# A change to a kernel

A Trainium2 kernel in raw Bass. Each change is traced through the code before it is run; then its result is given, and at the end why.

## The inputs

From the reference program:

~~~python
D_MODEL = 1024
BATCH = 1
SEQ = 256
DEPTH = 2
CHUNK = 64
HEAD_DIM = 64
N_Q_HEADS = D_MODEL // HEAD_DIM
GQA_GROUP = 8
N_KV_HEADS = N_Q_HEADS // GQA_GROUP
WINDOW = 128
WIN_CHUNKS = WINDOW // CHUNK
ROPE_THETA = 10000.0
CONV_CHANNELS = D_MODEL
CONV_WIDTH = 31
D_FF = 2816
FFN_CONV_WIDTH = 3
EPS = 1e-5
NEG_INF = -1e30
ATTN_W = N_Q_HEADS * HEAD_DIM
KV_W = N_KV_HEADS * HEAD_DIM
IN_PROJ = ATTN_W + 2 * KV_W + 2 * CONV_CHANNELS + 2 * D_MODEL
SPLITS = (ATTN_W, ATTN_W + KV_W, ATTN_W + 2 * KV_W, ATTN_W + 2 * KV_W + 2 * CONV_CHANNELS)
kernel_name = 'hybrid_swa_sink_conformer_conv_convffn'
_drawn_inputs = setup_inputs
def setup_inputs(seed: int = 0) -> dict:
    key = jax.random.key(seed)
    ks = jax.random.split(key, 20)
    f32 = jnp.float32
    def nrm(k, shape, scale):
        return jax.random.normal(k, shape, f32) * scale
    x = jax.random.normal(ks[0], (BATCH, SEQ, D_MODEL), f32)
    stream_offset = jax.random.randint(ks[1], (BATCH,), 0, 64, dtype=jnp.int32) * CHUNK
    positions = stream_offset[:, None] + jnp.arange(SEQ, dtype=jnp.int32)[None, :]
    return {
        'x': x,
        'positions': positions,
        'attn_norm_g': 1.0 + nrm(ks[2], (DEPTH, D_MODEL), 0.02),
        'w_in': nrm(ks[3], (DEPTH, D_MODEL, IN_PROJ), D_MODEL ** -0.5),
        'attn_sinks': nrm(ks[4], (DEPTH, N_Q_HEADS), 0.5),
        'w_attn_o': nrm(ks[5], (DEPTH, ATTN_W, D_MODEL), ATTN_W ** -0.5),
        'conv_dw_w': nrm(ks[6], (DEPTH, CONV_WIDTH, CONV_CHANNELS), CONV_WIDTH ** -0.5),
        'conv_dw_b': nrm(ks[7], (DEPTH, CONV_CHANNELS), 0.02),
        'conv_ln_g': 1.0 + nrm(ks[8], (DEPTH, CONV_CHANNELS), 0.02),
        'conv_ln_b': nrm(ks[9], (DEPTH, CONV_CHANNELS), 0.02),
        'w_conv_o': nrm(ks[10], (DEPTH, CONV_CHANNELS, D_MODEL), CONV_CHANNELS ** -0.5),
        'w_out': nrm(ks[11], (DEPTH, D_MODEL, D_MODEL), D_MODEL ** -0.5),
        'ffn_norm_g': 1.0 + nrm(ks[12], (DEPTH, D_MODEL), 0.02),
        'w_ffn_up': nrm(ks[13], (DEPTH, D_MODEL, 2 * D_FF), D_MODEL ** -0.5),
        'ffn_dw_w': nrm(ks[14], (DEPTH, FFN_CONV_WIDTH, 2 * D_FF), FFN_CONV_WIDTH ** -0.5),
        'ffn_dw_b': nrm(ks[15], (DEPTH, 2 * D_FF), 0.02),
        'w_ffn_down': nrm(ks[16], (DEPTH, D_FF, D_MODEL), D_FF ** -0.5),
        'final_norm_g': 1.0 + nrm(ks[17], (D_MODEL,), 0.02),
    }
def setup_inputs(seed=0):
    import zlib
    import numpy as np
    out = dict(_drawn_inputs(seed))
    spreads = {}
    factors = {'attn_norm_g': 4.548,
     'attn_sinks': 8.0,
     'conv_dw_b': 2.673,
     'conv_ln_g': 4.945,
     'conv_ln_b': 5.633,
     'ffn_norm_g': 2.891,
     'ffn_dw_b': 2.8,
     'final_norm_g': 2.871}
    for name, (base, spread) in spreads.items():
        noise = np.random.default_rng([zlib.crc32(name.encode()), seed]).standard_normal(out[name].shape)
        drawn = base * np.exp(spread * noise) if base else spread * noise
        out[name] = __import__('jax').numpy.asarray(drawn.astype(out[name].dtype))
    for name, factor in factors.items():
        out[name] = (out[name] * factor).astype(out[name].dtype)
    return out
~~~

## The kernel

This version passes the check below. Parts that the changes do not touch are left out, as marked.

~~~python
import concourse.bass as bass
from concourse import mybir
from contextlib import ExitStack
DEPTH, D_MODEL, SEQ = 2, 1024, 256
CHUNK, HEAD_DIM, N_HEADS, N_KV = 64, 64, 16, 2
CONV_WIDTH, D_FF = 31, 2816
THETA, EPS = 10000.0, 1e-5
P = 128
NT = D_MODEL // P
T = SEQ
FT = D_FF // P
N_CHUNKS = SEQ // CHUNK
N_PAIRS = N_HEADS // 2
GROUPS = N_CHUNKS * N_KV
# ... lines 15 to 29 left out
DOWN_BANKS, DOWN_PAIRS = (2, 0, 1, 2, 0, 1, 2, 1), (0, 0, 0, 1, 1, 2, 2, 3)
# ... lines 31 to 39 left out
CONV_PAIRS, POOL_TILE, LAST_TILE = ((0, 1), (3, 4), (5, 6)), 2, 7
# ... lines 41 to 61 left out
def hybrid_encoder(nc, x_in, pos_in, const_in, par_in, gf_in, w_in, y_out):
# ... lines 63 to 65 left out
    with ctx:
        def sb(name, shape, dt=f32):
            return ctx.enter_context(nc.sbuf_tensor(name, shape, dt))
        def pb(name):
            return ctx.enter_context(nc.psum_tensor(name, [P, 2, T], f32))
        def sem(name):
            return ctx.enter_context(nc.semaphore(name))
        raw = [sb(f"raw{s}", [P, UNIT]) for s in range(RING)]
        whi = [sb(f"whi{s}", [P, UNIT], f32r) for s in range(RING)]
        wlo = [sb(f"wlo{s}", [P, UNIT], f32r) for s in range(RING)]
        x = sb("x", [P, NT, T])
        h_both, o_both = sb("h_both", [P, NT, 2, T], f32r), sb("o_both", [P, NT, 2, T], f32r)
        hh, hl = h_both[:, :, 0, :], h_both[:, :, 1, :]
        oh, ol = o_both[:, :, 0, :], o_both[:, :, 1, :]
# ... lines 80 to 86 stand in the diff
        upad = sb("upad", [P, NT, CONV_WIDTH - 1 + T])
        cv = sb("cv", [P, NT, T])
        gate = sb("gate", [P, 2, NT, T])
        qk = sb("qk", [P, 4096])
# ... lines 91 to 94 left out
        y_rows = qk[:, 0:2048].rearrange("p (b t) -> p b t", b=4)
        two_sums = qk[:, 2048:2560].rearrange("p (a t) -> p a t", a=2)
        products = [qk[:, 2560 + 512 * b:3072 + 512 * b].rearrange("p (a t) -> p a t", a=2) for b in range(PRODUCT_BUFFERS)]
        kvraw = sb("kvraw", [P, 2, T])
        kr = sb("kr", [P, N_KV, T])
        vwin = sb("vwin", [P, N_CHUNKS, P])
        probs = [sb(f"probs{i}", [P, GROUP_PAIRS, P]) for i in range(2)]
        probsT = [sb(f"probsT{i}", [P, GROUP_PAIRS, P]) for i in range(2)]
        top = sb("top", [P, GROUPS, GROUP_PAIRS, 2])
        less_top = sb("less_top", [P, GROUPS, GROUP_PAIRS, 2])
        mass = sb("mass", [P, GROUPS, GROUP_PAIRS, 2])
        whole, rstd = sb("whole", [P, GROUPS, GROUP_PAIRS]), sb("rstd", [P, T])
        rope_a = gate[:, 1, 4:6, :]
# ... lines 108 to 113 stand in the diff
        mean_parts = kvraw[:, 0, :]
        four = ctx.enter_context(nc.psum_tensor("four", [P, 4, 2, T], f32))
        pu = [four[:, s, :, :] for s in range(RING)]
        ps = [pb(f"ps{i}") for i in range(2)]
        pt, po, pc = pb("pt"), four[:, 3, :, :], pb("pc")
        banks = [four[:, 2:4, :, :], four[:, 0:2, :, :]]
        sums, lows = [pair[:, :, 0, :] for pair in banks], [pair[:, :, 1, :] for pair in banks]
        low_copies = [kr, kvraw]
# ... lines 122 to 124 left out
        down_rows = [four_rows[n] for n in (2, 0, 3, 1)]
        up, parts = [ps[0], ps[1]], [pt, pc]
        x_rows = gate[:, 0, :, :].rearrange("p n t -> p (n t)").rearrange("p (a c) -> p a c", a=2)
        gains = gate[:, 1, 0:4, :].rearrange("p (b n) t -> p b (n t)", b=2)
        square_rows = [tile[:, :, :].rearrange("p a t -> p (a t)") for tile in (kvraw, kr, vwin, probs[0])]
        row_sums, row_parts = sb("row_sums", [P, 4]), sb("row_parts", [P, 2])
        row_logs, row_roots = sb("row_logs", [P, 2]), sb("row_roots", [P, 2])
        angles = ps[0][:, 0, :]
        swish = [pt, pc]
        fold = [h32[:, n, :] for n in range(2)]
        outputs = po[:, 0, :].rearrange("p (b t) -> p b t", b=GROUP_PAIRS)
        raw_in = [sem(f"raw_in{s}") for s in range(RING)]
        piece_in = [[sem(f"piece_in{s}_{p}") for p in range(PIECES)] for s in range(RING)]
        hi_ready = [sem(f"hi_ready{s}") for s in range(RING)]
        lo_ready = [sem(f"lo_ready{s}") for s in range(RING)]
        unit_done = [sem(f"unit_done{s}") for s in range(RING)]
        x_in_s = [sem(f"x_in{p}") for p in range(NT // 2)]
        c_in, matrices_in, pos_s, gf_in_s = sem("const_in"), sem("matrices_in"), sem("pos_in"), sem("gf_in")
        par_in_s = [sem(f"par_in{l}") for l in range(DEPTH)]
        x_copied, folded = sem("x_copied"), sem("folded")
        squares_added = sem("squares_added")
        copied, x_kept, glu_scaled, abs_ready = sem("copied"), sem("x_kept"), sem("glu_scaled"), sem("abs_ready")
        first_added, half_low = sem("first_added"), sem("half_low")
        setup, table, act_table = sem("setup"), sem("table"), sem("act_table")
        par_ready, pad_zero = sem("par_ready"), sem("pad_zero")
        quarters_done, quarters_kept = sem("quarters_done"), sem("quarters_kept")
        up_low, up_sum = sem("up_low"), sem("up_sum")
        x_moved, rows_turned, rows_added = sem("x_moved"), sem("rows_turned"), sem("rows_added")
        row_sum, row_part, row_log, row_root = sem("row_sum"), sem("row_part"), sem("row_log"), sem("row_root")
        y_gained, y_last = sem("y_gained"), sem("y_last")
        sq_ready, stat_done, ln_done, rstd_ready = sem("sq_ready"), sem("stat_done"), sem("ln_done"), sem("rstd_ready")
        h32_ready, hh_ready, hl_ready, x_ready = sem("h32_ready"), sem("hh_ready"), sem("hl_ready"), sem("x_ready")
        glu_tanh, u_ready, conv_step = sem("glu_tanh"), sem("u_ready"), sem("conv_step")
        tap_products, products_added, pool_conv = sem("tap_products"), sem("products_added"), sem("pool_conv")
        kv_raw, rot_done, rope_ab, rope_done = sem("kv_raw"), sem("rot_done"), sem("rope_ab"), sem("rope_done")
        vt_done, v_ready = sem("vt_done"), sem("v_ready")
        s_done, mx_step, exp_done, den_step, p_ready = sem("s_done"), sem("mx_step"), sem("exp_done"), sem("den_step"), sem("p_ready")
        tr_done, pt_ready, pv_done, oh_ready, ol_ready = sem("tr_done"), sem("pt_ready"), sem("pv_done"), sem("oh_ready"), sem("ol_ready")
        xc_ready, t_ready, silu_ready, uh_ready, ul_ready = sem("xc_ready"), sem("t_ready"), sem("silu_ready"), sem("uh_ready"), sem("ul_ready")
        gate_ready, m_step = sem("gate_ready"), sem("m_step")
        rest_added, down_done, up_ready, f_conv0, f_tap, f_silu, f_ready, fh_ready, fl_ready = [
            sem(n) for n in ("rest_added", "down_done", "up_ready", "f_conv0", "f_tap", "f_silu", "f_ready", "fh_ready", "fl_ready")]
        y_ready, y_out_s = sem("y_ready"), sem("y_out")
# ... lines 168 to 195 left out
        def _(sp):
            def load_unit(s, at):
                sp.dma_start(raw[s][:, :], w_in[at, :, :].rearrange("a p n -> p (a n)")).then_inc(raw_in[s], 16)
            def load_pieces(s, first, last):
                at = slice(first * PIECE, last * PIECE)
                sp.dma_start(raw[s][:, at], w_in[s:s + 1, :, at].rearrange("a p n -> p (a n)")).then_inc(piece_in[s][first], 16)
            def load_x(first, last):
                at = slice(2 * first, 2 * last)
                sp.dma_start(x[:, at, :], x_in[:, at, :]).then_inc(x_in_s[first], 16)
# ... lines 205 to 212 left out
            sp.dma_start(pos_i, pos_in.partition_broadcast(P)).then_inc(pos_s, 16)
            load_pieces(2, 0, 4)
            sp.wait_ge(lo_ready[0], PIECES)
            load_unit(0, slice(RING, RING + 1))
            sp.dma_start(par_all[:, 0:NPAR], par_in[:, 0:NPAR]).then_inc(par_in_s[0], 16)
            sp.dma_start(const[:, NEARLY:], const_in[:, NEARLY:]).then_inc(matrices_in, 16)
            for r in range(1, DEPTH * USES):
                for s in range(RING):
# ... lines 221 to 233 stand in the diff
                pool.wait_ge(hi_ready[s], hi_count(n))
                nc.gpsimd.tensor_tensor(wlo[s][:, :], raw[s][:, :], whi[s][:, :].bitcast(f32), ALU.subtract).then_inc(lo_ready[s], 1)
            def split_low_in_halves():
                pool.wait_ge(hi_ready[0], hi_count(1))
                for at, ready in ((slice(0, UNIT // 2), half_low), (slice(UNIT // 2, UNIT), lo_ready[0])):
                    nc.gpsimd.tensor_tensor(wlo[0][:, at], raw[0][:, at], whi[0][:, at].bitcast(f32), ALU.subtract).then_inc(ready, 1)
            def add_products(l, n):
# ... lines 241 to 243 left out
                nc.gpsimd.tensor_tensor(two_sums, two_sums, products[n % PRODUCT_BUFFERS], ALU.add).then_inc(products_added, 1)
            def end_products(l):
                n = PRODUCTS - 2
                pool.wait_ge(products_added, l * ADDITIONS + n)
                nc.gpsimd.tensor_tensor(two_sums[:, 0, :], two_sums[:, 0, :], two_sums[:, 1, :], ALU.add).then_inc(products_added, 1)
                pool.wait_ge(tap_products, l * PRODUCTS + n + 2)
                pool.wait_ge(products_added, l * ADDITIONS + n + 1)
                nc.gpsimd.tensor_tensor(cv[:, POOL_TILE, :], two_sums[:, 0, :], products[n % PRODUCT_BUFFERS][:, 0, :], ALU.add).then_inc(pool_conv, 1)
            for s in range(RING):
                for p in range(PIECES):
                    at = slice(p * PIECE, (p + 1) * PIECE)
                    pool.wait_ge(hi_ready[s], p + 1)
                    nc.gpsimd.tensor_tensor(wlo[s][:, at], raw[s][:, at], whi[s][:, at].bitcast(f32), ALU.subtract).then_inc(lo_ready[s], 1)
# ... lines 257 to 274 left out
        def _(act):
            A = nc.scalar.activation
            act.dma_start(const[:, 0:NEARLY], const_in[:, 0:NEARLY]).then_inc(c_in, 16)
            def split_high(l, s, n):
                act.wait_ge(raw_in[s], (l * USES + n) * 16)
                act.wait_ge(unit_done[s], l * USES + n)
                A(whi[s][:, :], raw[s][:, :], ACT.Copy).then_inc(hi_ready[s], 1)
# ... lines 282 to 291 left out
            def tap_product(l, n):
# ... lines 293 to 300 left out
                for k in range(2 * n, min(2 * n + 2, TAPS)):
                    src, w = upad[:, POOL_TILE, k:k + T], par_all[:, at + k:at + k + 1]
# ... lines 303 to 307 left out
            def high_piece(s, p):
                at = slice(p * PIECE, (p + 1) * PIECE)
                act.wait_ge(piece_in[s][PIECE_LOADS[s][p]], 16)
                A(whi[s][:, at], raw[s][:, at], ACT.Copy).then_inc(hi_ready[s], 1)
            def load_roots():
                act.preload_act_table_set("natural_log_exp_and_others")
            def inverse_root(bank, stats, roots, out):
                act.wait_ge(stat_done, stats)
                A(bank, bank, ACT.Ln, bias=const[:, C_EPS:C_EPS + 1]).then_inc(ln_done, 1)
                act.wait_ge(ln_done, roots)
                A(out, bank, ACT.Exp, scale=-0.5).then_inc(rstd_ready, 1)
            def keep_quarters(bank, n):
                act.wait_ge(quarters_done, n)
                A(mean_parts, bank, ACT.Copy).then_inc(quarters_kept, 1)
# ... lines 322 to 326 left out
            def high_pair(high, ready, before, p, src):
                act.wait_ge(h32_ready, before + 2 * p + 2)
                A(high[:, 2 * p:2 * p + 2, :], src, ACT.Copy).then_inc(ready, 1)
            def square(p):
                A(po[:, :, :] if p == 0 else sq[:, 2 * p:2 * p + 2, :], x[:, 2 * p:2 * p + 2, :], ACT.Square).then_inc(sq_ready, 1)
# ... lines 332 to 356 left out
            for l in range(DEPTH):
                par = par_all[:, l * NPAR:(l + 1) * NPAR]
                for i in range(NT):
# ... lines 360 to 366 left out
                    A(kvraw[:, i % 2, :], pu[u % RING][:, 1, :], ACT.Tanh, scale=0.5).then_inc(glu_tanh, 1)
# ... lines 368 to 446 left out
                for i in range(NT):
# ... lines 448 to 461 left out
                    A(gate[:, :, i, :], pu[u % RING][:, :, :], ACT.Tanh, scale=0.5).then_inc(gate_ready, 1)
# ... lines 463 to 485 left out
                def keep_low(i, u):
                    act.wait_ge(unit_done[u % RING], finished(l, u))
                    A(low_copies[i % 2][:, :, :], lows[i % 2], ACT.Copy).then_inc(up_low, 1)
                for i in range(4):
# ... lines 490 to 492 left out
                    A(hh[:, 2 * i:2 * i + 2, :], co_out[i], ACT.Copy, scale=0.5).then_inc(hh_ready, 1)
# ... lines 494 to 496 left out
                for i in range(4):
                    act.wait_ge(x_ready, l * 8 + i + 1)
                    y = co_out[i]
                    A(ps[0][:, :, :] if i == 0 else sq[:, 2 * i:2 * i + 2, :], y, ACT.Square).then_inc(sq_ready, 1)
# ... lines 501 to 516 left out
                def hidden_high(i):
                    act.wait_ge(f_ready, k0 + i + 1)
                    A(f_both[i][:, 0, :], parts[i % 2][:, 1, :], ACT.Copy).then_inc(fh_ready, 1)
# ... lines 520 to 530 left out
                def next_input(p):
                    act.wait_ge(x_ready, l * 8 + 4 + p + 1)
                    A(po[:, :, :] if p == 0 else sq[:, 2 * p:2 * p + 2, :], down[p][:, :, :], ACT.Square).then_inc(sq_ready, 1)
# ... lines 534 to 556 left out
            for n, b in enumerate((0, 2, 1, 3)):
# ... lines 558 to 562 left out
                A(square_rows[b], down_rows[b], ACT.Square, accum_out=row_sums[:, b:b + 1]).then_inc(row_sum, 1)
                act.wait_ge(row_sum, n + 1)
                part, log, root = [tile[:, token_tile:token_tile + 1] for tile in (row_parts, row_logs, row_roots)]
                if b % 2 == 0:
                    A(part, row_sums[:, b:b + 1], ACT.Identity, scale=1.0 / D_MODEL, bias=const[:, C_EPS:C_EPS + 1]).then_inc(row_part, 1)
                else:
                    act.wait_ge(row_part, token_tile + 1)
                    A(log, row_sums[:, b:b + 1], ACT.Ln, scale=1.0 / D_MODEL, bias=part).then_inc(row_log, 1)
                    act.wait_ge(row_log, token_tile + 1)
# ... lines 572 to 580 stand in the diff
            V.memset(vwin[CHUNK:P, 0, :], 0.0).then_inc(setup, 1)
            done = [0]
            def step(instruction):
                done[0] += 1
                instruction.then_inc(table, 1)
                dve.wait_ge(table, done[0])
            def angle_turns(scale, turns):
                step(V.tensor_scalar(turns, ang, 1.0 / sum(pi_parts(scale)), ROUNDING, ALU.mult, ALU.add))
# ... lines 589 to 599 left out
            def normalise(l):
                dve.wait_ge(rstd_ready, l * 3 + 1)
                def low(p):
                    dve.wait_ge(hh_ready, l * 8 + p + 1)
                    V.tensor_tensor(hl[:, 2 * p:2 * p + 2, :], down[p][:, :, :],
                                    hh[:, 2 * p:2 * p + 2, :].bitcast(f32), ALU.subtract).then_inc(hl_ready, 1)
                scale_glu(l, 0)
                scale_glu(l, 1)
                for p in range(NT // 2):
                    if l > 0:
                        dve.wait_ge(x_kept, (l - 1) * 4 + p + 1)
                    for t in (2 * p, 2 * p + 1):
                        gain = const[:, C_GAIN + l * NT + t:C_GAIN + l * NT + t + 1]
                        V.scalar_tensor_tensor(down[p][:, t % 2, :], down[p][:, t % 2, :], gain, rstd[:, :],
                                               ALU.mult, ALU.mult).then_inc(h32_ready, 1)
# ... lines 615 to 619 left out
            def scale_glu(l, i):
                dve.wait_ge(unit_done[i], finished(l, U_GLU + i))
                V.tensor_tensor(pu[i][:, :, :], pu[i][:, :, :], rstd[:, :].unsqueeze(1).to_broadcast([P, 2, T]),
                                ALU.mult).then_inc(glu_scaled, 1)
            def glu(l, i):
                u = U_GLU + i
                dve.wait_ge(glu_tanh, l * NT + i + 1)
                V.scalar_tensor_tensor(upad[:, i, CONV_WIDTH - 1:], kvraw[:, i % 2, :], 1.0, pu[u % RING][:, 0, :],
                                       ALU.add, ALU.mult).then_inc(u_ready, 1)
# ... lines 629 to 643 stand in the diff
                V.tensor_copy(down[p][:, :, :], x[:, 2 * p:2 * p + 2, :]).then_inc(copied, 1)
                dve.wait_ge(copied, p + 1)
                gained_low(0, p)
            add_squares_of(0, 1)
# ... lines 648 to 650 left out
            step(V.tensor_copy(pu[2][:, 0, :], pos_i))
# ... lines 652 to 655 left out
            for l in range(DEPTH):
                par = par_all[:, l * NPAR:(l + 1) * NPAR]
                normalise(l)
                def conv(first, last):
                    for n in range(first, last):
                        pair = n // TAPS
                        for j in range(2):
# ... lines 663 to 667 left out
                            if k == TAPS:
                                dve.wait_ge(conv_step, l * 2 * CONV_STEPS + 2 * n + j)
                                V.tensor_tensor(cv[:, t, :], pc[:, 0, :], cv[:, t, :], ALU.add).then_inc(conv_step, 1)
# ... lines 671 to 677 left out
                            if begins and k == 0:
                                V.tensor_scalar(sums, upad[:, t, 0:T], w, par[:, PA_CB + t:PA_CB + t + 1], ALU.mult, ALU.add).then_inc(conv_step, 1)
                            elif begins:
                                V.tensor_scalar(sums, upad[:, t, k:k + T], w, None, ALU.mult).then_inc(conv_step, 1)
                            else:
                                out = cv[:, t, :] if ends else sums
                                V.scalar_tensor_tensor(out, upad[:, t, k:k + T], w, sums, ALU.mult, ALU.add).then_inc(conv_step, 1)
# ... lines 685 to 702 left out
                def rotate(n, src, tiles, scale, outs):
# ... lines 704 to 709 left out
                    V.scalar_tensor_tensor(a, src, scale, c, ALU.mult, ALU.mult).then_inc(rope_ab, 1)
                    V.tensor_tensor(b, b, s, ALU.mult).then_inc(rope_ab, 1)
# ... lines 712 to 715 left out
                def maxima(n):
                    keys = CHUNK if n % N_CHUNKS == 0 else P
                    scores = ps[n % 2][:, :, :].rearrange("p a (b t) -> p (a b) t", t=P)[:, :, 0:keys]
                    first = (l * GROUPS + n) * 3
                    dve.wait_ge(s_done, l * GROUPS + n + 1)
                    V.tensor_reduce(top[:, n, :, 0], scores, AX.X, ALU.max).then_inc(mx_step, 1)
                    dve.wait_ge(mx_step, first + 1)
                    V.tensor_reduce(less_top[:, n, :, 0], top[:, n, :, :], AX.X, ALU.max, negate=True).then_inc(mx_step, 1)
                    dve.wait_ge(mx_step, first + 2)
                    V.tensor_reduce(mass[:, n, :, 0], less_top[:, n, :, :], AX.X, ALU.add).then_inc(mx_step, 1)
# ... lines 726 to 737 left out
                def denominators(n):
                    keys = CHUNK if n % N_CHUNKS == 0 else P
                    first = (l * GROUPS + n) * 2
                    dve.wait_ge(exp_done, l * GROUPS + n + 1)
                    V.tensor_reduce(whole[:, n, :], mass[:, n, :, :], AX.X, ALU.add).then_inc(den_step, 1)
                    dve.wait_ge(den_step, first + 1)
# ... lines 744 to 746 left out
                def low_of_o(n):
# ... lines 748 to 750 left out
                    V.tensor_tensor(ol[at], outputs, oh[at].bitcast(f32), ALU.subtract).then_inc(ol_ready, 1)
# ... lines 752 to 773 left out
                def merge_attention(i):
# ... lines 775 to 778 left out
                    V.scalar_tensor_tensor(g0, g0, 1.0, pu[u % RING][:, :, :], ALU.add, ALU.mult).then_inc(m_step, 1)
                assert step_now == CONV_STEPS
                dve.wait_ge(stat_done, l * 4 + 2)
                for p in range(NT // 2):
                    c2 = cv[:, 2 * p:2 * p + 2, :]
                    V.tensor_tensor(c2, c2, ps[0][:, 0, :].unsqueeze(1).to_broadcast([P, 2, T]), ALU.subtract).then_inc(xc_ready, 1)
                for p in (1, 2):
# ... lines 786 to 788 left out
                    V.tensor_tensor(pc[:, :, :], sq[:, 2 * p:2 * p + 2, :], pc[:, :, :], ALU.add).then_inc(squares_added, 1)
                dve.wait_ge(sq_ready, l * 12 + 8)
                dve.wait_ge(squares_added, l * 5 + 2)
                V.tensor_tensor(fold[0], sq[:, 7, :], pc[:, 1, :], ALU.add).then_inc(squares_added, 1)
                V.tensor_tensor(pc[:, 0, :], sq[:, 6, :], pc[:, 0, :], ALU.add).then_inc(squares_added, 1)
                dve.wait_ge(squares_added, l * 5 + 4)
                V.tensor_tensor(fold[1], fold[0], pc[:, 0, :], ALU.add).then_inc(squares_added, 1)
# ... lines 796 to 798 left out
                for p in range(NT // 2):
                    c2 = cv[:, 2 * p:2 * p + 2, :]
                    dve.wait_ge(xc_ready, l * 4 + p + 1)
                    V.tensor_tensor(c2, c2, ps[1][:, 1, :].unsqueeze(1).to_broadcast([P, 2, T]), ALU.mult).then_inc(t_ready, 1)
                for p in range(NT // 2):
# ... lines 804 to 806 left out
                    V.tensor_tensor(ul[:, 2 * p:2 * p + 2, :], swish[p % 2][:, :, :], uh[:, 2 * p:2 * p + 2, :].bitcast(f32),
                                    ALU.subtract).then_inc(ul_ready, 1)
# ... lines 809 to 812 left out
                for i in range(4):
                    y = co_out[i]
                    if i < WIDE:
                        dve.wait_ge(up_low, copied_low(l, i))
                        V.tensor_tensor(y, y, low_copies[i % 2][:, :, :], ALU.add).then_inc(up_sum, 1)
# ... lines 818 to 821 left out
                    V.scalar_tensor_tensor(y, gate[:, 1, 2 * i:2 * i + 2, :], 1.0, y, ALU.add, ALU.mult).then_inc(m_step, 1)
                    dve.wait_ge(m_step, l * 12 + 4 + 2 * i + 1)
                    V.tensor_tensor(y, y, gate[:, 0, 2 * i:2 * i + 2, :], ALU.add).then_inc(m_step, 1)
                    dve.wait_ge(hh_ready, l * 8 + 4 + i + 1)
                    V.scalar_tensor_tensor(hl[:, 2 * i:2 * i + 2, :], y, 0.5, hh[:, 2 * i:2 * i + 2, :].bitcast(f32),
                                           ALU.mult, ALU.subtract).then_inc(hl_ready, 1)
                def input_low(i):
                    y = co_out[i]
                    dve.wait_ge(uh_ready, l * 12 + 8 + i + 1)
                    for t in (2 * i, 2 * i + 1):
                        last = V.scalar_tensor_tensor(ul[:, t, :], y[:, t % 2, :], par[:, PA_FG + t:PA_FG + t + 1],
                                                      uh[:, t, :].bitcast(f32), ALU.mult, ALU.subtract)
                    last.then_inc(ul_ready, 1)
# ... lines 835 to 845 stand in the diff
                    u = U_OUT + i
                    dve.wait_ge(unit_done[u % RING], finished(l, u))
                    x2 = x[:, 2 * i:2 * i + 2, :]
                    y = co_out[i]
                    if i < WIDE:
                        V.tensor_tensor(x2, lows[i % 2], x2, ALU.add).then_inc(rest_added, 1)
                        dve.wait_ge(rest_added, l * (WIDE + NT) + i + 1)
                    V.tensor_tensor(y, y, x2, ALU.add).then_inc(x_ready, 1)
                    if i >= 2:
                        add_squares(i - 1)
                    if i == 3:
# ... lines 857 to 864 stand in the diff
                k0 = l * FT
                def scale_up(i):
                    ab, total = i % 2, sums[i % 2]
                    dve.wait_ge(up_low, copied_low(l, WIDE + i))
                    V.tensor_tensor(total, total, low_copies[ab][:, :, :], ALU.add).then_inc(up_sum, 1)
                    dve.wait_ge(up_sum, copied_low(l, WIDE + i))
                    V.tensor_tensor(up[ab][:, :, :], total, rstd[:, :].unsqueeze(1).to_broadcast([P, 2, T]),
                                    ALU.mult).then_inc(up_ready, 1)
                def older_taps(i):
                    k, ab = k0 + i, i % 2
                    for m in range(4):
# ... lines 876 to 883 left out
                        V.scalar_tensor_tensor(acc, up[ab][:, half, 0:T - shift], par[:, col:col + 1], acc,
                                               ALU.mult, ALU.add).then_inc(f_tap, 1)
                def hidden_product(i):
                    dve.wait_ge(f_tap, (k0 + i) * 4 + 4)
                    dve.wait_ge(f_silu, k0 + i + 1)
                    V.tensor_tensor(parts[i % 2][:, 1, :], parts[i % 2][:, 0, :], fbuf[:, i % 2, 1, :], ALU.mult).then_inc(f_ready, 1)
                def hidden_low(i):
                    dve.wait_ge(fh_ready, k0 + i + 1)
                    V.tensor_tensor(f_both[i][:, 1, :], parts[i % 2][:, 1, :], f_both[i][:, 0, :].bitcast(f32),
                                    ALU.subtract).then_inc(fl_ready, 1)
# ... lines 894 to 902 left out
                if l < DEPTH - 1:
# ... lines 904 to 906 left out
                    for m in range(NT):
                        bank, rest = four[:, DOWN_BANKS[m], :, :], fbuf[:, m % 2, 0, :]
# ... lines 909 to 912 left out
                        V.tensor_tensor(rest, bank[:, 1, :], x[:, m, :], ALU.add).then_inc(rest_added, 1)
# ... lines 914 to 926 left out
            def normalised(b):
                dve.wait_ge(row_root, b // 2 + 1)
                V.scalar_tensor_tensor(y_rows[:, b, :], down_rows[b], row_roots[:, b // 2:b // 2 + 1], gains[:, b % 2, :],
                                       ALU.mult, ALU.mult).then_inc(y_ready, 1)
# ... lines 931 to 934 left out
                last = V.transpose(rows, blocks)
            last.then_inc(rows_turned, 1)
            dve.wait_ge(rows_turned, 1)
            for n, b in enumerate((0, 2, 1)):
# ... lines 939 to 949 stand in the diff
            def product(out, s, block, hi, lo, start, stop, accumulate=False):
                w = slice(block * P, block * P + P)
                MM(out, whi[s][:, w], hi, start=start, stop=False, skip_group_check=accumulate)
                MM(out, whi[s][:, w], lo, start=False, stop=False, skip_group_check=accumulate)
                return MM(out, wlo[s][:, w], hi, start=False, stop=stop, skip_group_check=accumulate)
            def unit(s, into, uses_before, hi, lo, ready=None, between={}):
                pe.wait_ge(hi_ready[s], hi_count(uses_before))
                pe.wait_ge(lo_ready[s], lo_count(s, uses_before))
                for m in range(2):
                    for k in range(NT):
                        if (m, k) in between:
                            between[m, k]()
                        if ready is not None and m == 0 and k % 2 == 0:
                            ready(k // 2)
                        last = product(pu[into][:, m, :], s, 2 * k + m, hi[:, k, :], lo[:, k, :], k == 0, k == NT - 1)
                last.then_inc(unit_done[s], 1)
# ... lines 966 to 972 stand in the diff
                pe.wait_ge(sem, value)
                for t in tiles:
                    rows = slice(QUARTER * (t % 4), QUARTER * (t % 4) + QUARTER)
                    last = MM(bank[rows, :], quarter[:, :], src[:, t, :], start=(t < 4), stop=True, skip_group_check=True)
                if last_tiles:
# ... lines 978 to 984 stand in the diff
            def paired_unit(s, hi, lo, before, sums):
                for p in range(NT // 2):
                    before(p)
                    for k in (2 * p, 2 * p + 1):
                        for m in range(2):
                            last = product(pu[s][:, m, :], s, 2 * k + m, hi[:, k, :], lo[:, k, :], k == 0 and m == 0, k == NT - 1, True)
# ... lines 991 to 994 left out
            def unit_by_parts(s, hi, lo, hi_part, lo_part, then=None):
                for p in range(NT // 2):
# ... lines 997 to 1003 left out
                    for k, m in places:
                        w = slice((2 * k + m) * P, (2 * k + m + 1) * P)
                        MM(pu[s][:, m, :], whi[s][:, w], lo[:, k, :], start=False, stop=False, skip_group_check=True)
                    pe.wait_ge(lo_ready[s], p + 1)
                    for k, m in places:
                        w = slice((2 * k + m) * P, (2 * k + m + 1) * P)
                        last = MM(pu[s][:, m, :], wlo[s][:, w], hi[:, k, :], start=False, stop=(k == NT - 1), skip_group_check=True)
                    if p == 2 and then is not None:
# ... lines 1012 to 1018 stand in the diff
                    if u >= RING:
                        pe.wait_ge(*result_read(l, u - RING))
                    unit(u % RING, u % RING, uses(l, u), hi, lo, ready, between)
# ... lines 1022 to 1032 left out
                def scores(n):
# ... lines 1034 to 1037 left out
                    for j in range(GROUP_PAIRS):
                        for m in (n, n + 1):
                            c = m % N_CHUNKS
                            keys, queries = slice(max(c - 1, 0) * CHUNK, (c + 1) * CHUNK), slice(CHUNK * c, CHUNK * c + CHUNK)
                            bank = ps[m % 2][:, :, :].rearrange("p a (b t) -> p (a b) t", t=P)
# ... lines 1043 to 1047 left out
                def transpose_probs(n):
# ... lines 1049 to 1052 left out
                    bank = pt[:, :, :].rearrange("p a (b t) -> p (a b) t", t=P)
# ... lines 1054 to 1069 left out
                def squared(n):
                    return sq_ready, l * 12 + n
                h_ready = parts_ready(hh_ready, l * 8, hl_ready, l * 8)
                def unscaled_parts(p):
# ... lines 1074 to 1081 stand in the diff
                    pe.wait_ge(table, 7)
                    unit_by_parts(U_GLU + 2, uh, ul, uh_ready, ul_ready)
                else:
                    pe.wait_ge(x_ready, (l - 1) * 8 + 7)
# ... lines 1086 to 1111 left out
                nc.tensor.transpose(windows[0:CHUNK, 0, :], kvraw[:, 1, 0:CHUNK], ident).then_inc(vt_done, 1)
# ... lines 1113 to 1149 left out
                sum_quarters(ps[0][:, 1, :], cv, range(0, 4), False, *convolved(1))
                sum_quarters(ps[0][:, 1, :], cv, range(4, 8), True, *convolved(3))
                group_half(0, 1)
                add_quarters(ps[0][:, 0, :], l * 1 + 1, True, True)
# ... lines 1154 to 1160 stand in the diff
                u_parts = parts_ready(uh_ready, l * 12 + 4, ul_ready, l * 12 + 4)
                merged = parts_ready(hh_ready, l * 8 + 4, hl_ready, l * 8 + 4)
                scaled = parts_ready(uh_ready, l * 12 + 8, ul_ready, l * 12 + 8)
                def high_products(u, to, both, ks, m):
                    for k in ks:
                        w = slice((2 * k + m) * P, (2 * k + m + 1) * P)
                        MM(to[:, m, :, :].rearrange("p a t -> p (a t)"), whi[u % RING][:, w], both[:, k, :, :].rearrange("p a t -> p (a t)"),
                           start=(k == 0), stop=False, skip_group_check=True)
# ... lines 1169 to 1198 left out
                for first, both, hi, lo, ready in ((U_CO, u_both, uh, ul, u_parts), (U_OUT, h_both, hh, hl, merged)):
                    for i in range(4):
                        pe.wait_ge(*pair_read(l, first + i))
                        if i == 0:
                            wide_in_pairs(first, banks[0], both, ready)
                        elif i < WIDE:
                            wide_unit(first + i, banks[i % 2], both)
                        else:
# ... lines 1207 to 1214 stand in the diff
                    pe.wait_ge(up_ready, l * FT + i - 1)
                    wide_unit(U_FFN + i, banks[i % 2], u_both)
                def down_columns(d):
                    u = U_FFN + FT + d
# ... lines 1219 to 1221 left out
                    for m in sorted({m for m, _ in places}):
                        bank = DOWN_BANKS[m]
# ... lines 1224 to 1345 left out
~~~

## The check

Each version is built for the chip and then run in the instruction-level simulator with its race detector on. The run must end, and the outputs must be finite and agree with the reference within bounds. A version can fail by a data race, a semaphore race, a deadlock, NaN or inf, wrong values, a read of memory that it has not written, or a refusal by the build. The simulator fills memory that was never written with NaN and refuses most reads of bytes that still belong to an earlier tile.

## Change 1, to the kernel above

~~~diff
--- before.py
+++ after.py
@@ -80,7 +80,8 @@
         u_both = sb("u_both", [P, NT, 2, T], f32r)
         uh, ul = u_both[:, :, 0, :], u_both[:, :, 1, :]
         const = sb("const", [P, NCONST])
-        ones = sb("ones", [P, P])
+        ones_r = sb("ones", [P, P], f32r)
+        ones = ones_r[:, :].bitcast(f32)
         quarter = sb("quarter", [P, QUARTER])
         par_all = sb("par_all", [P, DEPTH * NPAR])
         cos, sin = sb("cos", [P, T]), sb("sin", [P, T])
@@ -108,6 +109,7 @@
         f_both = [both[:, n, :, :] for both in (o_both, h_both) for n in range(NT)]
         f_more = sb("f_more", [P, 4, 2, T], f32r)
         f_both += [both[:, n, :, :] for both, n in [(f_more, n) for n in range(4)] + [(u_both, 6), (u_both, 7)]]
+        totals = f_more[:, 0, :, :]
         f_rows = [tile.rearrange("p a t -> p (a t)") for tile in f_both]
         pos_i, turns = probs[0][:, 0:2, :].bitcast(i32), probsT[0][:, 2:4, :]
         ang, aabs = gate[:, 0, 0, :], gate[:, 0, 1, :]
@@ -221,13 +223,13 @@
                     if (r, s) != (1, 0):
                         sp.wait_ge(lo_ready[s], lo_count(s, r - 1))
                         load_unit(s, slice(r * RING + s, r * RING + s + 1))
-            for b in range(3):
-                sp.wait_ge(y_ready, b + 1)
+            for n, b in enumerate((0, 1, 3)):
+                sp.wait_ge(y_ready, n + 1)
                 sp.dma_start(y_out[:, b, :], y_rows[:, b, :]).then_inc(y_out_s, 16)
             sp.wait_ge(y_out_s, 16 * 4)
         @block.gpsimd
         def _(pool):
-            nc.gpsimd.memset(ones[:, :], 1.0 / D_MODEL).then_inc(setup, 1)
+            nc.gpsimd.memset(ones_r[:, :], 1.0 / D_MODEL).then_inc(setup, 1)
             nc.gpsimd.memset(quarter[:, :], 1.0 / QUARTER).then_inc(setup, 1)
             nc.gpsimd.memset(upad[:, :, 0:CONV_WIDTH - 1], 0.0).then_inc(pad_zero, 1)
             def split_low(s, n):
@@ -572,9 +574,9 @@
                     A(root, log, ACT.Exp, scale=-0.5).then_inc(row_root, 1)
             act.wait_ge(row_root, 2)
             act.wait_ge(y_gained, 1)
-            A(y_rows[:, 3, :], down_rows[3], ACT.Copy, scale=row_roots[:, 1:2]).then_inc(y_last, 1)
+            A(y_rows[:, 2, :], down_rows[2], ACT.Copy, scale=row_roots[:, 1:2]).then_inc(y_last, 1)
             act.wait_ge(y_last, 1)
-            act.dma_start(y_out[:, 3, :], y_rows[:, 3, :]).then_inc(y_out_s, 16)
+            act.dma_start(y_out[:, 2, :], y_rows[:, 2, :]).then_inc(y_out_s, 16)
         @block.vector
         def _(dve):
             V = nc.vector
@@ -629,15 +631,18 @@
             def add_squares_of(l, p):
                 dve.wait_ge(sq_ready, l * 12 + p + 1)
                 if p > 1:
-                    dve.wait_ge(first_added, l * 5 + 1)
+                    dve.wait_ge(first_added, l * 6 + 1)
                 V.tensor_tensor(po[:, :, :], sq[:, 2 * p:2 * p + 2, :], po[:, :, :], ALU.add).then_inc(first_added, 1)
             def fold_first_squares(l):
                 dve.wait_ge(sq_ready, l * 12 + 4)
-                dve.wait_ge(first_added, l * 5 + 2)
+                dve.wait_ge(first_added, l * 6 + 2)
                 V.tensor_tensor(fold[0], sq[:, 7, :], po[:, 1, :], ALU.add).then_inc(first_added, 1)
                 V.tensor_tensor(po[:, 0, :], sq[:, 6, :], po[:, 0, :], ALU.add).then_inc(first_added, 1)
-                dve.wait_ge(first_added, l * 5 + 4)
-                V.tensor_tensor(fold[1], fold[0], po[:, 0, :], ALU.add).then_inc(first_added, 1)
+                dve.wait_ge(first_added, l * 6 + 4)
+                V.tensor_tensor(totals[:, 0, :], fold[0], po[:, 0, :], ALU.add)
+                V.tensor_tensor(po[:, 0, :], fold[0], po[:, 0, :], ALU.add).then_inc(first_added, 1)
+                dve.wait_ge(first_added, l * 6 + 5)
+                V.tensor_tensor(totals[:, 1, :], po[:, 0, :], totals[:, 0, :].bitcast(f32), ALU.subtract).then_inc(first_added, 1)
             dve.wait_ge(c_in, 16)
             for p in range(NT // 2):
                 dve.wait_ge(x_in_s[min(p, 2)], 16)
@@ -835,11 +840,11 @@
                 def add_squares(i):
                     dve.wait_ge(sq_ready, l * 12 + 8 + i + 1)
                     if i > 1:
-                        dve.wait_ge(folded, l * 5 + i - 1)
+                        dve.wait_ge(folded, l * 6 + i - 1)
                     V.tensor_tensor(ps[0][:, :, :], sq[:, 2 * i:2 * i + 2, :], ps[0][:, :, :], ALU.add).then_inc(folded, 1)
                 def fold_last():
                     dve.wait_ge(sq_ready, l * 12 + 12)
-                    dve.wait_ge(folded, l * 5 + 2)
+                    dve.wait_ge(folded, l * 6 + 2)
                     V.tensor_tensor(fold[0], sq[:, 7, :], ps[0][:, 1, :], ALU.add).then_inc(folded, 1)
                     V.tensor_tensor(ps[0][:, 0, :], sq[:, 6, :], ps[0][:, 0, :], ALU.add).then_inc(folded, 1)
                 for i in range(4):
@@ -857,8 +862,11 @@
                         fold_last()
                     input_low(i)
                     if i == 3:
-                        dve.wait_ge(folded, l * 5 + 4)
-                        V.tensor_tensor(fold[1], fold[0], ps[0][:, 0, :], ALU.add).then_inc(folded, 1)
+                        dve.wait_ge(folded, l * 6 + 4)
+                        V.tensor_tensor(totals[:, 0, :], fold[0], ps[0][:, 0, :], ALU.add)
+                        V.tensor_tensor(ps[0][:, 0, :], fold[0], ps[0][:, 0, :], ALU.add).then_inc(folded, 1)
+                        dve.wait_ge(folded, l * 6 + 5)
+                        V.tensor_tensor(totals[:, 1, :], ps[0][:, 0, :], totals[:, 0, :].bitcast(f32), ALU.subtract).then_inc(folded, 1)
                     dve.wait_ge(x_ready, l * 8 + i + 1)
                     V.tensor_copy(x2, y).then_inc(x_copied, 1)
                 dve.wait_ge(rstd_ready, l * 3 + 3)
@@ -939,11 +947,11 @@
                 dve.wait_ge(down_done, NT - 1 + n + 1)
                 V.tensor_tensor(down_rows[b], down_rows[b], x_rows[:, b // 2, 512 * (b % 2):512 * (b % 2) + 512], ALU.add).then_inc(rows_added, 1)
             dve.wait_ge(gf_in_s, 16)
+            dve.wait_ge(row_sum, 2)
+            V.tensor_tensor(down_rows[2], down_rows[2], gains[:, 0, :], ALU.mult).then_inc(y_gained, 1)
             normalised(0)
             normalised(1)
-            dve.wait_ge(row_sum, 4)
-            V.tensor_tensor(down_rows[3], down_rows[3], gains[:, 1, :], ALU.mult).then_inc(y_gained, 1)
-            normalised(2)
+            normalised(3)
         @block.tensor
         def _(pe):
             MM = nc.tensor.matmul
@@ -966,7 +974,7 @@
             def sum_pair(bank, src, p, first, sem, value):
                 pe.wait_ge(sem, value)
                 for t in (2 * p, 2 * p + 1):
-                    last = MM(bank, ones[:, :], src[:, t, :], start=first and t == 2 * p, stop=(t == NT - 1), skip_group_check=True)
+                    last = MM(bank, ones, src[:, t, :], start=first and t == 2 * p, stop=(t == NT - 1), skip_group_check=True)
                 if p == NT // 2 - 1:
                     last.then_inc(stat_done, 1)
             def sum_quarters(bank, src, tiles, last_tiles, sem, value):
@@ -978,7 +986,7 @@
                     last.then_inc(quarters_done, 1)
             def add_quarters(bank, n, first, last):
                 pe.wait_ge(quarters_kept, n)
-                total = MM(bank, ones[:, :], mean_parts, start=first, stop=last, skip_group_check=True)
+                total = MM(bank, ones, mean_parts, start=first, stop=last, skip_group_check=True)
                 if last:
                     total.then_inc(stat_done, 1)
             pe.wait_ge(setup, 3)
@@ -1012,7 +1020,7 @@
                         then()
                 last.then_inc(unit_done[s], 1)
             for _ in range(WARMUPS):
-                MM(pu[1][:, 0, 0:P], ones[:, :], ones[:, :], start=True, stop=True)
+                MM(pu[1][:, 0, 0:P], ones, ones, start=True, stop=True)
             ident = const[:, C_ID:C_ID + P]
             for l in range(DEPTH):
                 def standard(u, hi, lo, ready=None, between={}):
@@ -1074,8 +1082,9 @@
                     pe.wait_ge(uh_ready, l * 12 + p + 1)
                     pe.wait_ge(ul_ready, l * 12 + p + 1)
                 def first_total():
-                    pe.wait_ge(first_added, l * 5 + 5)
-                    MM(po[:, 0, :], ones[:, :], fold[1], start=True, stop=True, skip_group_check=True).then_inc(stat_done, 1)
+                    pe.wait_ge(first_added, l * 6 + 6)
+                    MM(po[:, 0, :], ones_r[:, :], totals[:, 0, :], start=True, stop=False, skip_group_check=True)
+                    MM(po[:, 0, :], ones_r[:, :], totals[:, 1, :], start=False, stop=True, skip_group_check=True).then_inc(stat_done, 1)
                 if l == 0:
                     unit_by_parts(U_GLU, uh, ul, uh_ready, ul_ready)
                     unit_by_parts(U_GLU + 1, uh, ul, uh_ready, ul_ready, first_total)
@@ -1154,7 +1163,7 @@
                 group_half(1, 1)
                 def sum_variance():
                     pe.wait_ge(squares_added, l * 5 + 5)
-                    MM(ps[1][:, 0, :], ones[:, :], fold[1], start=True, stop=True, skip_group_check=True).then_inc(stat_done, 1)
+                    MM(ps[1][:, 0, :], ones, fold[1], start=True, stop=True, skip_group_check=True).then_inc(stat_done, 1)
                 standard(U_AO + 2, oh, ol, None, {
                     (1, 2): sum_variance})
                 standard(U_AO + 3, oh, ol)
@@ -1207,8 +1216,9 @@
                             narrow_unit(first + i, four[:, 0, :, :], hi, lo)
                 pe.wait_ge(*pair_read(l, U_FFN))
                 wide_in_pairs(U_FFN, banks[0], u_both, scaled)
-                pe.wait_ge(folded, l * 5 + 5)
-                MM(ps[0][:, 0, :], ones[:, :], fold[1], start=True, stop=True, skip_group_check=True).then_inc(stat_done, 1)
+                pe.wait_ge(folded, l * 6 + 6)
+                MM(ps[0][:, 0, :], ones_r[:, :], totals[:, 0, :], start=True, stop=False, skip_group_check=True)
+                MM(ps[0][:, 0, :], ones_r[:, :], totals[:, 1, :], start=False, stop=True, skip_group_check=True).then_inc(stat_done, 1)
                 pe.wait_ge(x_copied, l * 4 + 4)
                 wide_unit(U_FFN + 1, banks[1], u_both)
                 for i in range(2, FT):
~~~

### Trace

1. Hunks in order.
- `ones` becomes the f32 bitcast of `ones_r`, an f32r tensor of the same [128,128] size.
- `totals = f_more[:, 0, :, :]`, [P,2,T] f32r, the bytes of `f_both[16]`.
- SP stores y blocks 0, 1, 3 on `y_ready` 1..3. Pool memsets `ones_r`.
- ACT makes and stores block 2 instead of 3 (`y_gained`, `y_last`, `y_out_s`).
- `first_added` goes from 5 to 6 per layer. DVE writes both halves of `totals` and writes `po[:, 0, :]` once more.
- `folded` goes from 5 to 6 per layer, likewise with `ps[0][:, 0, :]`.
- DVE tail: the gain on `down_rows[2]` follows `row_sum` 2, then `normalised` 0, 1, 3.
- PE: `ones[:, :]` becomes `ones` in the f32 matmuls. The two statistic matmuls become two f32r matmuls each, after count 6.

2. Does `first_added` add up? Layer 0: `add_squares_of(0, 1)` gives 1. p=2 waits for 0*6+1 and gives 2. `fold_first_squares` waits for 2, gives 3 (`fold[0]`) and 4 (`po[:, 0, :]`), waits for 4, and the `po` total gives 5. It waits for 5, and the low part gives 6. PE waits for 6. Layer 1 starts at 6: its p=2 wait is 7, the fold waits are 8, 10 and 11, and PE waits for 12. The totals match. The layer 1 calls are in lines left out; they call the same functions.

3. `folded`: at i=2 `add_squares(1)` gives 1. At i=3 `add_squares(2)` waits for l*6+1 and gives 2. `fold_last` waits for 2 and gives 3 and 4. The new block waits for 4, gives 5, waits for 5, gives 6. PE waits for l*6+6. For layer 1 these are 7, 8, 10, 11, 12. No printed line keeps an old multiple of 5 on either semaphore; `squares_added` keeps its own five and its own `fold[1]`.

4. The write of `totals[:, 0, :]` carries no increment. Can the third instruction or PE see it early? The next DVE instruction increments to 5, and DVE waits for 5 before reading `totals[:, 0, :].bitcast(f32)`. The Trainium skill's VectorE page warns that a same-engine read after write needs a semaphore or one intervening DVE op; here both stand between. The PSUM page calls the VectorE queue strict FIFO, and engine-attached updates fire on completion. `input_low` uses the same form: two writes, one increment on `last`, with PE reading both tiles. This holds.

5. The first new instruction reads `po[:, 0, :]` and the second writes it with no wait between. The second is later in a FIFO stream and writes an element only after reading it, at the same offsets and over the same length as the first's read. It therefore likely does not overtake the first's reads, though no wait shows it. Both read values that were complete at count 4 (`fold[0]` at 3, `po` at 4), so neither operand is stale. Both instructions compute the identical f32 sum, so the low part is sum minus rounded sum.

6. Is there a bank conflict on the newly written banks? `po` is `four[:, 3]`, one 2 KiB bank. The last DVE access is the subtraction with increment 6, and PE writes the bank only after 6. ACT's `Ln` on the bank waits for `stat_done`. The squares that ACT wrote there precede through `sq_ready`. In `ps[0]` the DVE accesses likewise lie between `sq_ready` and the PE wait for `folded` 6. The former code already kept DVE in the bank until just before this handoff. No overlap appears.

7. Who else uses `f_more[:, 0]`? `f_both` lists `o_both` 0-7, `h_both` 8-15, then `f_more` 16-19. Hidden tile 16 is written by `hidden_high(16)` on ACT and `hidden_low(16)` on DVE, and read by the down products.
- Layer 0 first totals against the fold write: PE read, `stat_done`, ACT `Exp`, `rstd_ready`, which DVE awaits in `normalise`.
- Fold totals against `hidden_high(16)`: ACT's root waits for the PE statistic; the tile follows `scale_up` with that `rstd`.
- Layer 1 first totals against layer 0 down products: `fold_first_squares(1)` waits for `sq_ready` 16. ACT's fourth square waits for `x_ready` 8, meaning that every output tile has its sum. Each output needs hidden tile 16, so the matmuls reading it are complete. The exact down wait is left out, but a finished x tile requires it.

8. The f32r pair of matmuls. Both operands are f32r: `ones_r[:, :]` [128,128] and `totals[:, h, :]` [128,256], unit stride. The output is 256 f32 columns in one bank. `start=True` clears and overwrites, setting bits over those columns; the second adds. Only the second increments `stat_done`, so l*4 numbering stays. 1/1024 is a power of two, so rounding `ones_r` loses nothing, and high plus low keep the sum far better than one rounded part. Each DVE instruction has one PSUM input. A DVE write to f32r occurs already in `hl` and `ul`.

9. Could the memset into f32r be refused? Pool already writes f32r through `wlo`; a memset with this dtype is not seen elsewhere in the printed lines, and the Trainium skill does not say that it is barred. Some doubt stays. Readers of `ones` use the f32 view of those bytes, and PE still waits for `setup` 3.

10. The tail. ACT goes b = 0, 2, 1, 3. `row_sum` 2 is the completion of `Square` of `down_rows[2]`, which had to follow its `rows_added`; that wait is in lines 558-562, left out. ACT's later part and log steps read `row_sums` and its root step reads `log`, not `down_rows[2]`. DVE then multiplies by `gains[:, 0, :]`, right for b=2 (b % 2 = 0). Banks: `down_rows` takes `four_rows` 2, 0, 3, 1, so b=2 is bank 3. Meanwhile ACT squares b=1 in bank 0 and b=3 in bank 1, and PE can at most still be finishing other banks. No bank is shared.

11. `normalised(0)` and `(1)` wait for `row_root` 1, `normalised(3)` for 2, after both squares of its token tile, so removing `row_sum` 4 loses nothing. ACT waits for `row_root` 2 and `y_gained` 1, reads bank 3 with `row_roots[:, 1:2]` while DVE reads bank 1. `y_ready` is 1, 2, 3 for blocks 0, 1, 3, which is SP's order; four stores make `y_out_s` 64. ACT's own transfer follows `y_last`.

12. Deadlock? DVE's wait for `row_sum` 2 needs `rows_added` 2, and all three additions are issued before it. ACT needs nothing later from DVE until `y_gained`. The chain ends.

13. Forecast: every count, alias and bank closes on printed lines. The riskiest new access is `totals` over hidden tile 16 in layer 1, closed by the `sq_ready` wait `l * 12 + 4`. The memset dtype and unseen lines are the remaining doubts. A pass is expected.

Verdict before the run: it passes the check (chance of passing: 85 in 100).

### Result

The version was refused by the build.

~~~text
AssertionError: memset: ap has dtype dt.float32r, which MEMSET cannot write (the compiler back end fails NEFF generation with NCC_IXCG864, an ISA check); memset a float32 bitcast of the access pattern instead, ap.bitcast(dt.float32), which fills it with the constant's float32 bits (a float32r matmul truncates the low 12 mantissa bits of whatever the tile holds)
  line 1352, in kernel: hybrid_encoder(nc, *args, out)
  line 230, in hybrid_encoder: @block.gpsimd
  line 232, in _: nc.gpsimd.memset(ones_r[:, :], 1.0 / D_MODEL).then_inc(setup, 1)
~~~

## Trying a fix

Step 9 raised this doubt and left it open: the message, at line 232, refuses `nc.gpsimd.memset(ones_r[:, :], 1.0 / D_MODEL)` because MEMSET cannot write dt.float32r. The change moved that destination from f32 to f32r. The repair can write through the f32 view `ones`; 1/1024 has zero low mantissa bits.

~~~diff
--- before.py
+++ after.py
@@ -230,5 +230,5 @@
         @block.gpsimd
         def _(pool):
-            nc.gpsimd.memset(ones_r[:, :], 1.0 / D_MODEL).then_inc(setup, 1)
+            nc.gpsimd.memset(ones, 1.0 / D_MODEL).then_inc(setup, 1)
             nc.gpsimd.memset(quarter[:, :], 1.0 / QUARTER).then_inc(setup, 1)
             nc.gpsimd.memset(upad[:, :, 0:CONV_WIDTH - 1], 0.0).then_inc(pad_zero, 1)
~~~

`ones` is the f32 bitcast of the same bytes, so the memset becomes legal, and `setup` keeps its count. A power of two survives truncation of the low 12 mantissa bits. The build stopped at this line, so later faults may have been hidden: the f32r statistic matmuls could meet a producer check on `ones_r`, and the reuse of hidden tile 16 or the unwaited pair of writes could draw the race detector. The printed counts close, so a pass is more likely than not. Chance of passing: 74 in 100.

The patched version passed the check.

The run confirms that the memset through `ones` builds, and that the counts, the reuse of hidden tile 16 and the f32r statistic matmuls pass the check; the patched version was not run on a chip. The patch cures the fault for the check. It adds no wait, gives up no part of the change and keeps the count of `setup`. The printed code shows no other memset into an f32r tensor.

## Why change 1 failed

The rule that decides the case is the build's: an output pattern of a MEMSET may not carry dtype float32r, whatever value it writes. It comes from the message alone. Before the change `ones` was declared without a dtype, so the default `dt=f32` of `sb` made the same memset legal. No semaphore, shape or order of events takes part.

On a chip. The build refuses this version, so no program exists and nothing reaches a chip.

The trace in hindsight. Step 9 reached the right line and left it open: "Pool already writes f32r through `wlo`; a memset with this dtype is not seen elsewhere in the printed lines". The `wlo` writes are `tensor_tensor` instructions, so they show that the engine may write f32r, not that MEMSET may. Step 13 then called `totals` over hidden tile 16 the riskiest access, kept the memset dtype as a remaining doubt, and forecast a pass.

The printed code held a strong hint. The printed writes to `whi`, `wlo`, `hl`, `ul` and `f_both` are computing instructions or an `ACT.Copy`, while `quarter`, `upad`, `vwin` and the former `ones` were f32 when memset. In the printed lines the changed one was the only memset into f32r. The pattern does not state the rule, but it marks the one unproven operand. The change had also already made the f32 view `ones` of the same bytes, so the doubt could have been removed at no cost.

Steps 2, 3, 10 and 11 recount correctly: six increments per layer on `first_added` and `folded`, and `y_ready` 1, 2, 3 for blocks 0, 1, 3. They do not bear on the refusal, and the patched version keeps those lines. Step 13 says too much when it lets every count, alias and bank close on printed lines: steps 2, 7 and 10 themselves rest on layer 1 calls, a down wait and a `rows_added` wait in lines left out. The forecast before the patched run, which says that the printed counts close, rests on the same lines.

To carry over. When a change gives an existing tensor the dtype float32r, check each of its writers by opcode: a memset may not write float32r, even where a `tensor_tensor` on the same engine does.
